# PSUM bank-set rotation for the output-projection ("wo") groups of the hybrid decoder step

A Trainium2 kernel in raw Bass, reviewed for correctness before it was run.

## The reference

~~~python
import math, functools
import jax, jax.numpy as jnp
from jax import lax
import numpy as np
D_MODEL = 2048
BATCH = 1
SEQ = 256
DEPTH = 1
DEC_BATCH = 8
DEC_SEQ = 4
PAST_LEN = 256
PAGE_SIZE = 128
GDN_HEADS = 8
GDN_DK = 128
GDN_DV = 128
GDN_CONV = 4
GDN_CHUNK = 64
GDN_QK_W = GDN_HEADS * GDN_DK
GDN_V_W = GDN_HEADS * GDN_DV
DSA_HEADS = 8
DSA_KV_HEADS = 2
DSA_HEAD_DIM = 128
IDX_HEADS = 8
IDX_DIM = 64
IDX_SCALE = IDX_HEADS ** -0.5 * IDX_DIM ** -0.5
DSA_TOPK = 256
Q_BLOCK = 128
ROPE_THETA = 500000.0
ROPE_FRACTION = 4
D_FF = 5632
FFN_CONV = 3
NORM_EPS = 1e-6
kernel_name = "hybrid_gdn_dsa_convffn_decode_step"
def _in_sizes():
    return (2 * GDN_QK_W + GDN_V_W, GDN_V_W, GDN_HEADS, GDN_HEADS,
            DSA_HEADS * DSA_HEAD_DIM, DSA_KV_HEADS * DSA_HEAD_DIM, DSA_KV_HEADS * DSA_HEAD_DIM,
            IDX_HEADS * IDX_DIM, IDX_DIM, IDX_HEADS, D_MODEL, D_MODEL)
def _split_cols(y):
    cuts, acc = [], 0
    for s in _in_sizes()[:-1]:
        acc += s
        cuts.append(acc)
    return jnp.split(y, cuts, axis=-1)
def _rmsnorm(x, g):
    xf = x.astype(jnp.float32)
    y = xf * lax.rsqrt(jnp.mean(xf * xf, axis=-1, keepdims=True) + NORM_EPS)
    return (y * g.astype(jnp.float32)).astype(x.dtype)
def _l2norm(x):
    xf = x.astype(jnp.float32)
    return xf * lax.rsqrt(jnp.sum(xf * xf, axis=-1, keepdims=True) + NORM_EPS)
def _partial_rotary(x, pos):
    d = x.shape[-1]
    rot = d // ROPE_FRACTION
    half = rot // 2
    inv_freq = ROPE_THETA ** (-jnp.arange(half, dtype=jnp.float32) * (2.0 / rot))
    ang = pos.astype(jnp.float32)[:, None] * inv_freq[None, :]
    cos = jnp.cos(ang)[:, None, :]
    sin = jnp.sin(ang)[:, None, :]
    xf = x.astype(jnp.float32)
    x1, x2 = xf[..., :half], xf[..., half:rot]
    out = jnp.concatenate([x1 * cos - x2 * sin, x2 * cos + x1 * sin, xf[..., rot:]], axis=-1)
    return out.astype(x.dtype)
def _causal_dwconv(x, buf, w):
    width = w.shape[0]
    t = x.shape[1]
    xx = jnp.concatenate([buf.astype(x.dtype), x], axis=1)
    y = xx[:, 0:t] * w[0]
    for i in range(1, width):
        y = y + xx[:, i:i + t] * w[i]
    return y, xx[:, -(width - 1):]
def _gated_delta_chunked(q, k, v, g, beta, s0):
    f32 = jnp.float32
    B, T, H, DK = q.shape
    DV = v.shape[-1]
    C = min(GDN_CHUNK, T)
    n = -(-T // C)
    pad = n * C - T
    def prep(a):
        a = a.astype(f32)
        a = jnp.pad(a, [(0, 0), (0, pad)] + [(0, 0)] * (a.ndim - 2))
        a = a.reshape((B, n, C) + a.shape[2:])
        a = jnp.moveaxis(a, 3, 2)
        return jnp.moveaxis(a, 1, 0)
    q, k, v, g, beta = prep(q), prep(k), prep(v), prep(g), prep(beta)
    gc = jnp.cumsum(g, axis=-1)
    incl = jnp.tril(jnp.ones((C, C), bool))
    strict = jnp.tril(jnp.ones((C, C), bool), -1)
    decay = jnp.exp(jnp.where(incl, gc[..., :, None] - gc[..., None, :], -jnp.inf))
    kk = jnp.einsum('nbhcd,nbhjd->nbhcj', k, k)
    a_mat = jnp.where(strict, beta[..., :, None] * kk * decay, 0.0)
    lhs = a_mat + jnp.eye(C, dtype=f32)
    rhs = jnp.concatenate([beta[..., None] * v, (beta * jnp.exp(gc))[..., None] * k], axis=-1)
    sol = lax.linalg.triangular_solve(lhs, rhs, left_side=True, lower=True, unit_diagonal=True)
    u_v, w_k = sol[..., :DV], sol[..., DV:]
    qk = jnp.einsum('nbhcd,nbhjd->nbhcj', q, k) * decay
    q_dec = q * jnp.exp(gc)[..., None]
    k_end = k * jnp.exp(gc[..., -1:] - gc)[..., None]
    g_end = jnp.exp(gc[..., -1])
    def step(S, xs):
        u_v_i, w_k_i, qk_i, q_dec_i, k_end_i, g_end_i = xs
        u = u_v_i - jnp.einsum('bhck,bhkv->bhcv', w_k_i, S)
        o = jnp.einsum('bhck,bhkv->bhcv', q_dec_i, S) + jnp.einsum('bhcj,bhjv->bhcv', qk_i, u)
        S = S * g_end_i[..., None, None] + jnp.einsum('bhck,bhcv->bhkv', k_end_i, u)
        return S, o
    s_fin, o = lax.scan(step, s0.astype(f32), (u_v, w_k, qk, q_dec, k_end, g_end))
    o = jnp.moveaxis(o, 0, 1)
    o = jnp.moveaxis(o, 2, 3).reshape(B, n * C, H, DV)[:, :T]
    return o, s_fin
def _gather_rows(x, idx):
    return jax.vmap(lambda xb, ib: xb[ib])(x, idx)
def _indexer_topk(iq, iw, ik, pos_q, pos_k, topk):
    rel = jax.nn.relu(jnp.einsum('bqhd,bkd->bqhk', iq.astype(jnp.float32), ik.astype(jnp.float32)))
    score = jnp.einsum('bqhk,bqh->bqk', rel, iw.astype(jnp.float32) * IDX_SCALE)
    causal = pos_k[None, None, :] <= pos_q[None, :, None]
    score = jnp.where(causal, score, -jnp.inf)
    _, idx = lax.top_k(score, topk)
    valid = jnp.take(pos_k, idx) <= pos_q[None, :, None]
    return idx, valid
def _attend_selected(q, k_sel, v_sel, valid):
    B, Tq, H, HD = q.shape
    KV = k_sel.shape[-2]
    qg = q.reshape(B, Tq, KV, H // KV, HD).astype(jnp.float32)
    s = jnp.einsum('bqkgd,bqjkd->bqkgj', qg, k_sel.astype(jnp.float32)) * (HD ** -0.5)
    s = jnp.where(valid[:, :, None, None, :], s, -jnp.inf)
    p = jax.nn.softmax(s, axis=-1)
    o = jnp.einsum('bqkgj,bqjkd->bqkgd', p.astype(v_sel.dtype), v_sel)
    return o.reshape(B, Tq, H * HD)
def _dsa_prompt(q, k, v, iq, ik, iw, pos):
    B, T = q.shape[:2]
    topk = min(DSA_TOPK, T // 4)
    def block(i):
        s = i * Q_BLOCK
        sl = lambda a: lax.dynamic_slice_in_dim(a, s, Q_BLOCK, axis=1)
        pos_q = lax.dynamic_slice_in_dim(pos, s, Q_BLOCK)
        idx, valid = _indexer_topk(sl(iq), sl(iw), ik, pos_q, pos, topk)
        return _attend_selected(sl(q), _gather_rows(k, idx), _gather_rows(v, idx), valid)
    o = lax.map(block, jnp.arange(T // Q_BLOCK))
    return jnp.moveaxis(o, 0, 1).reshape(B, T, -1)
def _dsa_sample(q, k, v, iq, ik, iw, pos, cache_k, cache_v, cache_idx_k, page_table):
    DB, Ts = q.shape[:2]
    page = cache_k.shape[1]
    past = page_table.shape[1] * page
    ik_past = cache_idx_k[page_table].reshape(DB, past, IDX_DIM)
    ik_all = jnp.concatenate([ik_past.astype(ik.dtype), ik], axis=1)
    L = past + Ts
    topk = min(DSA_TOPK, L // 4)
    idx, valid = _indexer_topk(iq, iw, ik_all, pos, jnp.arange(L), topk)
    in_past = (idx < past)[..., None, None]
    pidx = jnp.minimum(idx, past - 1)
    phys = jax.vmap(lambda pt, ib: pt[ib // page])(page_table, pidx)
    off = pidx % page
    nidx = jnp.clip(idx - past, 0, Ts - 1)
    k_sel = jnp.where(in_past, cache_k[phys, off].astype(k.dtype), _gather_rows(k, nidx))
    v_sel = jnp.where(in_past, cache_v[phys, off].astype(v.dtype), _gather_rows(v, nidx))
    return _attend_selected(q, k_sel, v_sel, valid)
def _layer(x, c, pos, gdn_buf, gdn_s0, ffn_buf, attend, p):
    B, T, _ = x.shape
    ada = jnp.dot(jax.nn.silu(c), p["w_ada"]) + p["b_ada"]
    sh1, sc1, gt1, sh2, sc2, gt2 = jnp.split(ada[:, None, :], 6, axis=-1)
    h = _rmsnorm(x, p["g_norm1"]) * (1.0 + sc1) + sh1
    (qkv_raw, z, a_raw, b_raw, dq, dk, dv, iq, ik, iw, gate_gdn, gate_dsa) = _split_cols(jnp.dot(h, p["w_in"]))
    qkv, gdn_buf_new = _causal_dwconv(qkv_raw, gdn_buf, p["w_gdn_conv"])
    qkv = jax.nn.silu(qkv)
    gq, gk, gv = jnp.split(qkv, [GDN_QK_W, 2 * GDN_QK_W], axis=-1)
    gq = _l2norm(gq.reshape(B, T, GDN_HEADS, GDN_DK)) * (GDN_DK ** -0.5)
    gk = _l2norm(gk.reshape(B, T, GDN_HEADS, GDN_DK))
    gv = gv.reshape(B, T, GDN_HEADS, GDN_DV)
    log_alpha = -jnp.exp(p["a_log"].astype(jnp.float32)) * jax.nn.softplus(
        a_raw.astype(jnp.float32) + p["dt_bias"].astype(jnp.float32))
    beta = jax.nn.sigmoid(b_raw.astype(jnp.float32))
    o_gdn, s_new = _gated_delta_chunked(gq, gk, gv, log_alpha, beta, gdn_s0)
    o_gdn = _rmsnorm(o_gdn.astype(x.dtype), p["g_gdn_norm"]) * jax.nn.silu(z.reshape(B, T, GDN_HEADS, GDN_DV))
    o_gdn = o_gdn.reshape(B, T, GDN_V_W)
    dq = _partial_rotary(dq.reshape(B, T, DSA_HEADS, DSA_HEAD_DIM), pos)
    dk = _partial_rotary(dk.reshape(B, T, DSA_KV_HEADS, DSA_HEAD_DIM), pos)
    dv = dv.reshape(B, T, DSA_KV_HEADS, DSA_HEAD_DIM)
    iq = _partial_rotary(iq.reshape(B, T, IDX_HEADS, IDX_DIM), pos)
    ik = _partial_rotary(ik[:, :, None, :], pos)[:, :, 0, :]
    o_dsa = attend(dq, dk, dv, iq, ik, iw, pos)
    mix = (jax.nn.sigmoid(gate_gdn) * jnp.dot(o_gdn, p["w_gdn_out"])
           + jax.nn.sigmoid(gate_dsa) * jnp.dot(o_dsa, p["w_dsa_out"]))
    x = x + gt1 * jnp.dot(mix, p["w_o"])
    h2 = _rmsnorm(x, p["g_norm2"]) * (1.0 + sc2) + sh2
    u, ffn_buf_new = _causal_dwconv(jnp.dot(h2, p["w_up"]), ffn_buf, p["w_ffn_conv"])
    u_gate, u_val = jnp.split(u + p["b_ffn_conv"], 2, axis=-1)
    x = x + gt2 * jnp.dot(jax.nn.silu(u_gate) * u_val, p["w_down"])
    return x, (dk, dv, ik, s_new.astype(gdn_s0.dtype), gdn_buf_new, ffn_buf_new)
def setup_inputs(seed: int = 0) -> dict:
    key = jax.random.key(seed)
    ks = jax.random.split(key, 40)
    f32 = jnp.float32
    n_pages = PAST_LEN // PAGE_SIZE
    n_used = DEC_BATCH * n_pages
    n_pool = n_used + n_used // 4
    in_cols = sum(_in_sizes())
    conv_w = 2 * GDN_QK_W + GDN_V_W
    L = DEPTH
    def nrm(k, shape, scale):
        return jax.random.normal(k, shape, f32) * scale
    page_table = jax.random.permutation(ks[0], n_pool)[:n_used].reshape(DEC_BATCH, n_pages).astype(jnp.int32)
    dt = jnp.exp(jax.random.uniform(ks[1], (L, GDN_HEADS), f32, math.log(1e-3), math.log(1e-1)))
    dt_bias = dt + jnp.log(-jnp.expm1(-dt))
    a_log = jnp.log(jax.random.uniform(ks[2], (L, GDN_HEADS), f32, 1.0, 16.0))
    return {
        "x_prompt": nrm(ks[3], (BATCH, SEQ, D_MODEL), 1.0),
        "x_sample": nrm(ks[4], (DEC_BATCH, DEC_SEQ, D_MODEL), 1.0),
        "c_prompt": nrm(ks[5], (BATCH, D_MODEL), 1.0),
        "c_sample": nrm(ks[6], (DEC_BATCH, D_MODEL), 1.0),
        "cache_k": nrm(ks[7], (L, n_pool, PAGE_SIZE, DSA_KV_HEADS, DSA_HEAD_DIM), 1.0),
        "cache_v": nrm(ks[8], (L, n_pool, PAGE_SIZE, DSA_KV_HEADS, DSA_HEAD_DIM), 1.0),
        "cache_idx_k": nrm(ks[9], (L, n_pool, PAGE_SIZE, IDX_DIM), 1.0),
        "page_table": page_table,
        "state_gdn": nrm(ks[10], (L, DEC_BATCH, GDN_HEADS, GDN_DK, GDN_DV), 0.1),
        "state_gdn_conv": nrm(ks[11], (L, DEC_BATCH, GDN_CONV - 1, conv_w), 1.0),
        "state_ffn_conv": nrm(ks[12], (L, DEC_BATCH, FFN_CONV - 1, 2 * D_FF), 1.0),
        "w_ada": nrm(ks[13], (L, D_MODEL, 6 * D_MODEL), 0.5 * D_MODEL ** -0.5),
        "b_ada": nrm(ks[14], (L, 6 * D_MODEL), 0.02),
        "g_norm1": 1.0 + nrm(ks[15], (L, D_MODEL), 0.02),
        "w_in": nrm(ks[16], (L, D_MODEL, in_cols), D_MODEL ** -0.5),
        "w_gdn_conv": nrm(ks[17], (L, GDN_CONV, conv_w), GDN_CONV ** -0.5),
        "a_log": a_log,
        "dt_bias": dt_bias,
        "g_gdn_norm": 1.0 + nrm(ks[18], (L, GDN_DV), 0.02),
        "w_gdn_out": nrm(ks[19], (L, GDN_V_W, D_MODEL), GDN_V_W ** -0.5),
        "w_dsa_out": nrm(ks[20], (L, DSA_HEADS * DSA_HEAD_DIM, D_MODEL), (DSA_HEADS * DSA_HEAD_DIM) ** -0.5),
        "w_o": nrm(ks[21], (L, D_MODEL, D_MODEL), D_MODEL ** -0.5),
        "g_norm2": 1.0 + nrm(ks[22], (L, D_MODEL), 0.02),
        "w_up": nrm(ks[23], (L, D_MODEL, 2 * D_FF), D_MODEL ** -0.5),
        "w_ffn_conv": nrm(ks[24], (L, FFN_CONV, 2 * D_FF), FFN_CONV ** -0.5),
        "b_ffn_conv": nrm(ks[25], (L, 2 * D_FF), 0.02),
        "w_down": nrm(ks[26], (L, D_FF, D_MODEL), D_FF ** -0.5),
        "g_final": 1.0 + nrm(ks[27], (D_MODEL,), 0.02),
    }
def reference(x_prompt, x_sample, c_prompt, c_sample, cache_k, cache_v, cache_idx_k, page_table,
              state_gdn, state_gdn_conv, state_ffn_conv, w_ada, b_ada, g_norm1, w_in, w_gdn_conv,
              a_log, dt_bias, g_gdn_norm, w_gdn_out, w_dsa_out, w_o, g_norm2, w_up, w_ffn_conv,
              b_ffn_conv, w_down, g_final):
    layer_params = dict(w_ada=w_ada, b_ada=b_ada, g_norm1=g_norm1, w_in=w_in, w_gdn_conv=w_gdn_conv,
                        a_log=a_log, dt_bias=dt_bias, g_gdn_norm=g_gdn_norm, w_gdn_out=w_gdn_out,
                        w_dsa_out=w_dsa_out, w_o=w_o, g_norm2=g_norm2, w_up=w_up,
                        w_ffn_conv=w_ffn_conv, b_ffn_conv=b_ffn_conv, w_down=w_down)
    B, T, _ = x_prompt.shape
    Ts = x_sample.shape[1]
    dtp = x_prompt.dtype
    past = page_table.shape[1] * cache_k.shape[2]
    pos_p = jnp.arange(T)
    pos_s = past + jnp.arange(Ts)
    conv_w = 2 * GDN_QK_W + GDN_V_W
    h_p, h_s = x_prompt, x_sample
    outs_p, outs_s = [], []
    for l in range(DEPTH):
        p = {name: arr[l] for name, arr in layer_params.items()}
        h_p, st_p = _layer(h_p, c_prompt, pos_p,
                           jnp.zeros((B, GDN_CONV - 1, conv_w), dtp),
                           jnp.zeros((B, GDN_HEADS, GDN_DK, GDN_DV), dtp),
                           jnp.zeros((B, FFN_CONV - 1, 2 * D_FF), dtp),
                           _dsa_prompt, p)
        attend_s = functools.partial(_dsa_sample, cache_k=cache_k[l], cache_v=cache_v[l],
                                     cache_idx_k=cache_idx_k[l], page_table=page_table)
        h_s, st_s = _layer(h_s, c_sample, pos_s, state_gdn_conv[l], state_gdn[l], state_ffn_conv[l],
                           attend_s, p)
        outs_p.append(st_p)
        outs_s.append(st_s)
    y_prompt = _rmsnorm(h_p, g_final)
    y_sample = _rmsnorm(h_s, g_final)
    stk = lambda outs, i: jnp.stack([o[i] for o in outs])
    return (y_prompt, y_sample,
            stk(outs_p, 0), stk(outs_p, 1), stk(outs_p, 2), stk(outs_p, 3), stk(outs_p, 4), stk(outs_p, 5),
            stk(outs_s, 0), stk(outs_s, 1), stk(outs_s, 2), stk(outs_s, 3), stk(outs_s, 4), stk(outs_s, 5))
_drawn_inputs = setup_inputs
def setup_inputs(seed=0):
    import zlib
    import numpy as np
    out = dict(_drawn_inputs(seed))
    spreads = {}
    factors = {'g_gdn_norm': 85.588,
     'g_norm2': 8.546,
     'b_ffn_conv': 8.0,
     'g_final': 22.47,
     'cache_k': 6.388,
     'cache_v': 5.04,
     'cache_idx_k': 5.765}
    for name, (base, spread) in spreads.items():
        noise = np.random.default_rng([zlib.crc32(name.encode()), seed]).standard_normal(out[name].shape)
        drawn = base * np.exp(spread * noise) if base else spread * noise
        out[name] = __import__('jax').numpy.asarray(drawn.astype(out[name].dtype))
    for name, factor in factors.items():
        out[name] = (out[name] * factor).astype(out[name].dtype)
    return out
~~~

## The kernel before

This version passed the check below.

Parts that the change does not touch are left out, as marked.

~~~python
from contextlib import ExitStack
import numpy as np
import concourse.bass as bass
from concourse import mybir
P = 128
D_MODEL, SEQ, DB, TS = 2048, 256, 8, 4
PAGE, PAST, NPOOL = 128, 256, 20
H, DK, CONV = 8, 128, 4
QH, KV, HD = 8, 2, 128
IH, ID = 8, 64
D_FF, FCONV = 5632, 3
ROPE_THETA, EPS = 500000.0, 1e-6
NS = DB * TS
N = SEQ + NS
NC = 1 + DB
NCP = NC + NC % 2
KT = D_MODEL // P
KS, CT = 4, 2
SLOT = KS * CT * P
RAW, RAW_I, RAW_M, RAW_A = 8, 6, 7, 4
RING, RING_I, RING_M, RING_A = 4, 3, 2, 2
QKV_T, Z_T, DSA_T = 3 * H, H, 16
FT = D_FF // P
FC = 4
NCH = FT // FC
HB = 4
LV = 7
LC, BL = 5, 32
L_S = PAST + TS
TOPK_P, TOPK_S = min(256, SEQ // 4), min(256, L_S // 4)
IDX_SCALE = IH ** -0.5 * ID ** -0.5
NEG_MASK, NEG_TAKEN, BIG = -2.0e38, -3.0e38, 1.0e30
HI_S = (CONV - 1) * DB
HI_F = (FCONV - 1) * DB
V_BADA = 0
V_G1 = V_BADA + 6 * KT
V_G2 = V_G1 + KT
V_GF = V_G2 + KT
V_WC = V_GF + KT
V_WF = V_WC + CONV * QKV_T
V_BF = V_WF + FCONV * 2 * FT
V_GN = V_BF + 2 * FT
V_ALL = V_GN + 1
PHASES = [("ada1", 2 * KT // CT * (KT // KS)), ("small", KT // KS), ("dsa", DSA_T // CT * (KT // KS)), ("z", Z_T // CT * (KT // KS)),
          ("qkv", QKV_T // CT * (KT // KS)), ("ada2", 4 * KT // CT * (KT // KS)),
          ("out", (KT // CT) * (2 * (KT // KS) + 2 * (H // KS))), ("wo", KT // CT * (KT // KS)),
          ("ffn", NCH * 2 * FC // CT * (KT // KS) + (NCH - 1) * KT // CT), ("last", KT // CT)]
BASE = {}
# ... lines 49 to 52 left out
NSLOTS = _b
BASE["in"] = BASE["small"]
N_DSA, N_Z, N_QKV, N_IN = 1, 1 + DSA_T // CT, (DSA_T + Z_T) // CT, 1 + (DSA_T + Z_T + QKV_T) // CT
D_ORDER = (6, 7, 4, 5, 0, 1, 2, 3)
TURNED = (0, 1, 2, 3, 5, 6, 7, 8)
LO_TILE = (12, 13, 14, 15, 10, 11, 8, 9)
U_0 = 10
UNITS = KV + QH
ADA_GROUP = [n // 2 + (n % 2) * (KT // CT) for n in range(2 * KT // CT)]
SQUARE_AT, RMS_AT, XR_AT, PAIR_AT = 3, 7, 8, 9
SAMPLE_AT = {9: 0, 10: 1, 13: 2}
# ... lines 64 to 72 left out
NA, ND = 4 * KT // CT * (KT // KS), (KT // CT) * (2 * (KT // KS) + H // KS)
FILL = "DAADAADAADAAD" * (ND // 5)
D_GROUPS = [g for m in range(KT // CT) for g in (("gd", m, KT // KS), ("ds", m, H // KS))] + [("gg", m, KT // KS) for m in range(KT // CT)]
D_SLOTS = [(n, s) for n, (_, _, k) in enumerate(D_GROUPS) for s in range(k)]
NFILL = NA + ND
assert FILL.count("A") == NA and FILL.count("D") == ND == len(D_SLOTS)
KIND = [(k, FILL[:j].count(k)) for j, k in enumerate(FILL)]
TB = 2
AK, AS = KS // TB, KT * TB // KS
D_AT = [j for j, (k, _) in enumerate(KIND) if k == "D"]
A_LAST = [j for j, (k, i) in enumerate(KIND) if k == "A" and i % AS == AS - 1]
TURN_AT = {a + 1: g for g, a in enumerate(A_LAST)}
TURN_COL = 4 * P - CT * TB * NCP
D_LAST = {j: D_SLOTS[i][0] for j, (k, i) in enumerate(KIND) if k == "D" and D_SLOTS[i][1] == D_GROUPS[D_SLOTS[i][0]][2] - 1}
assert all(KIND[j][0] == "D" for j in TURN_AT)
BASE["mix"] = BASE["ada2"]
BASE["go"] = BASE["mix"] + NFILL
assert BASE["go"] + 2 * (KT // CT) == BASE["wo"]
PST, NTAIL = 21, 5
HALVES = (0, P // 2)
NPAIR, QST = H // 2, 22
NPOS = NPAIR * PST + NTAIL
QUAD_POS = [1 + i * (NPAIR * PST - 2) // (2 * QST) for i in range(2 * QST)]
# ... lines 96 to 102 left out
GAPS = fill_gaps()
# ... lines 104 to 116 left out
SUPERS = ((0, 4), (4, 4), (8, 3))
# ... lines 118 to 206 left out
CONST_SIZE = {"ident": P, "ones": P, "folds": TB * NCP, "fold1": NCP, "eps": 1, "nhalf": 1, "one": 1, "neg": P, "lev": (LV - LC) * P, "levc": LC * BL, "idc": BL, "own": P // BL, "neg_s": P, "lev_s": 2 * P, "pnm": NS,
# ... lines 208 to 210 left out
DEAD = ("rope", "rotm", "causal", "causal_s")
def decoder_step(nc, A, O):
    f32, f32r, i32 = mybir.dt.float32, mybir.dt.float32r, mybir.dt.int32
    ALU, ACT, AX = mybir.AluOpType, mybir.ActivationFunctionType, mybir.AxisListType
    ds = bass.ds
    ctx = ExitStack()
    with ctx:
# ... lines 218 to 274 left out
        sq1 = Place(qkv_at).take("sq1", [P, KT, N])
        cond_u = Place(qkv_at + 4 * KT * N).take("cond_u", [P, CT * P])
        cond_2 = (cond_t, cond_u)
        qkv = pl.take("qkv", [P, QKV_T, N])
        z_at = pl.at
        z = pl.take("z", [P, Z_T, N])
        dsa_at = pl.at
        do_r = Place(dsa_at).take("do_r", [P, DSA_T, N], f32r)
        sg = Place(dsa_at).take("sg", [P, KT, N])
        mix_lo = Place(dsa_at).take("mix_lo", [P, KT, N], f32r)
        dsa = pl.take("dsa", [P, DSA_T, N])
        small_at = pl.at
        ikk = pl.take("ikk", [P, N])
        sm_iw = pl.take("sm_iw", [H, N])
        rows_at = pl.at
        rows = pl.take("rows", [H, 4, N])
        tail_at = pl.at
        ip = Place(in_at)
        ccx = ip.take("ccx", [P, QKV_T, NS])
        ctmp = ip.take("ctmp", [P, QKV_T, DB])
        wk_s = Place(ip.at).take("wk_s", [P, L_S])
        wsel = Place(ip.at + 4 * 272).take("wsel", [P, 2, P])
        ctl = ip.take("ctl", [P, QKV_T, HI_S])
        cpt = ip.take("cpt", [P, QKV_T, CONV - 1])
        ik_c = Place(ip.at).take("ik_c", [P, DB // 2, L_S])
        cy = ip.take("cy", [P, 2, CT, N])
        rt = ip.take("rt", [P, CT, N])
        bias_p = ip.take("bias_p", [P, P + SEQ])
        bias_s = ip.take("bias_s", [P, L_S])
        s_p = ip.take("s_p", [P, P + SEQ])
        s_s = ip.take("s_s", [P, L_S])
        p_t = ip.take("p_t", [P, 3, P])
        stat = ip.take("stat", [P, 4, 3])
        vtok = ip.take("vtok", [P, 2, KV * HD])
        vtok_s = ip.take("vtok_s", [P, KV * HD])
        pn = ip.take("pn", [P, NS])
        pn_t = ip.take("pn_t", [P, P])
        o_n = ip.take("o_n", [P, 2, P])
        iw_t = ip.take("iw_t", [P, 2, IH])
        iwc = ip.take("iwc", [P, 2])
        top8 = ip.take("top8", [P, 3, 8])
        lhs8 = Place(ip.at).take("lhs8", [IH, 2, P])
        sc_s = ip.take("sc_s", [P, L_S])
        iq_sw = ip.take("iq_sw", [P, IH // 2, NS])
        rel_s = ip.take("rel_s", [P, 2, L_S])
        q_m = ip.take("q_m", [P, 2, P])
        assert ip.at <= qkv_at, (ip.at, qkv_at)
        jp = Place(qkv_at)
        kt_c = jp.take("kt_c", [P, DB, KV, L_S])
        wk_p = jp.take("wk_p", [P, P + SEQ])
        p_tm = jp.take("p_tm", [P, 2, 2, P])
        sc_p = jp.take("sc_p", [P, P + SEQ])
        assert jp.at <= z_at
        zp = Place(z_at)
        sm_a = zp.take("sm_a", [H, N])
        sm_b = zp.take("sm_b", [H, N])
        sm_t = zp.take("sm_t", [H, 2, N])
        rel = zp.take("rel", [P, 4, SEQ])
        assert zp.at <= dsa_at
        tp = Place(tail_at)
        v_c = tp.take("v_c", [P, DB, PAST // PAGE, KV * HD])
        iqm = tp.take("iqm", [P, 2, P])
        np_ = Place(rows_at)
        sq = np_.take("sq", [P, 2, N])
        ht_at = np_.at
        hs = Place(ht_at).take("hs", [P, KT, NS])
        np_.at += 4 * HB * N
        sq_acc = Place(np_.at).take("sq_acc", [P, 2, N])
        hf = np_.take("hf", [P, HB, SEQ])
        amul = np_.take("amul", [P, KT, NC])
        gp = Place(in_at)
        bt = gp.take("bt", [P, 2, 4, P])
        btc = Place(gp.at).take("btc", [P, LC, 4, BL])
        tt = gp.take("tt", [P, 8, P])
        dec = Place(gp.at).take("dec", [P, 4, P])
        x_p = gp.take("x_p", [P, 4, P])
        x_c = x_p[:, 0, :].rearrange("p (c n) -> p c n", c=4)
        kend = gp.take("kend", [P, 4, P])
        assert gp.at <= rest_at
        sq_ = Place(rest_at)
        sqp = sq_.take("sqp", [P, 2 * H, SEQ])
        sqs = sq_.take("sqs", [P, 2 * H, NS])
        assert sq_.at <= qkv_at
        gq = Place(tail_at)
        st = gq.take("st", [P, 2, DB, P])
        rows_q = Place(gq.at).take("rows_q", [H, 4, H, NS])
        kmask = gq.take("kmask", [P, DB, P])
        qkd = gq.take("qkd", [P, 4, P])
        o_t = gq.take("o_t", [P, 4, P])
        u_t = gq.take("u_t", [P, 2, P])
        st_p = gq.take("st_p", [P, 2, P])
        st_fin = gq.take("st_fin", [P, 2, P])
        r_1 = gq.take("r_1", [P, 2, P])
        ttc = gq.take("ttc", [P, 8, BL])
        b_c = r_1[:, 0, :].rearrange("p (c n) -> p c n", c=4)
        nv_1 = gq.take("nv_1", [P, 2, P])
        gs = Place(dead_at)
        kv_s = gs.take("kv_s", [P, 2, P])
        kq_b = gq.take("kq_b", [P, 4, DB, 2 * TS])
        e_s = Place(gs.at).take("e_s", [P, P])
        x_s = gs.take("x_s", [P, P])
        qkd_s = gs.take("qkd_s", [P, P])
        ks_0 = Place(gs.at).take("ks_0", [P, 2, P])
        bt_s = gs.take("bt_s", [P, 2, P])
        tt_s = gs.take("tt_s", [P, 2, P])
        nv_s = gs.take("nv_s", [P, P])
        ks_1 = gs.take("ks_1", [P, 2, P])
        ks_2 = Place(gs.at).take("ks_2", [P, 2, P])
        r_s = gs.take("r_s", [P, P])
        u_s = gs.take("u_s", [P, P])
        ks_h = (ks_0, ks_1, ks_2, Place(gs.at).take("ks_3", [P, 2, P]))
        o_s = gs.take("o_s", [P, P])
        junk = gs.take("junk", [P, P])
        nv_0 = gs.take("nv_0", [P, 2, P])
        assert gs.at <= dead_end, (gs.at, dead_end)
        nv = [nv_0[:, 0, :], nv_0[:, 1, :], nv_1[:, 0, :], nv_1[:, 1, :]]
        NT = 2 * H + 2
        sm = Place(small_at)
        tb = sm.take("tb", [P, 8, NT])
        ln_t = sm.take("ln_t", [P, 2, NT])
        ik_t = sm.take("ik_t", [P, NT])
        fb = sm.take("fb", [P, 2, DB])
        eend = sm.take("eend", [P, H * DB + 2 * H])
        em = sm.take("em", [H, 2, H])
        ssq = sm.take("ssq", [P, 4])
        rsq = sm.take("rsq", [P, 4])
        ssq_s = sm.take("ssq_s", [P, 1])
        rsq_s = sm.take("rsq_s", [P, 1])
        assert sm.at <= rows_at
        T_GC, T_B, T_E, T_F, T_N, T_C, T_D, T_NE = range(8)
        t_q = lambda q, s: tb[:, q, 2 * H + s:2 * H + s + 1]
        t_p = lambda q, u, ch: tb[:, q, (ch % 2) * H + 2 * u + ch // 2:(ch % 2) * H + 2 * u + ch // 2 + 1]
        gc_q = lambda s: rows[:, 3, 0:2 * P].rearrange("p (q n) -> p q n", q=2)[:, s, :]
        rows_m = rows[:, 1:3, 0:SEQ]
        mix = Place(qkv_at + 2 * H * N * 4).take("mix_hi", [P, KT, N], f32r)
        fa = Place(qkv_at)
        act_hi = fa.take("act_hi", [P, 4 * FC, N], f32r)
        act_lo = fa.take("act_lo", [P, 4 * FC, N], f32r)
        assert fa.at <= dsa_at
        fp = Place(dsa_at)
        y_g = fp.take("y_g", [P, CT, N])
        y_v = fp.take("y_v", [P, CT, N])
        ftl = fp.take("ftl", [P, 2 * FT, HI_F])
        fpt = fp.take("fpt", [P, 2 * FT, FCONV - 1])
        assert fp.at <= rows_at
        fh = Place(np_.at)
        hcx = fh.take("hcx", [P, 2 * FT, NS])
        htmp = Place(ht_at).take("htmp", [P, 2 * FT, DB])
        for q_ in (pl, gq, tp, fh):
            assert q_.at <= nc.sbuf_usable_end, (q_.at, nc.sbuf_usable_end)
        bank = [ctx.enter_context(nc.psum_tensor(f"bank{i}", [P, 512], f32)) for i in range(8)]
        hs_p = bank[2][:, :].rearrange("p (k n) -> p k n", k=KT)
        def sem(name):
            return ctx.enter_context(nc.semaphore(name))
        raw_in = [sem(f"raw_in{i}") for i in range(RAW)]
        raw_free = [sem(f"raw_free{i}") for i in range(RAW)]
        hi_ready = sem("hi_ready")
        lo_ready = sem("lo_ready")
        ring_free = sem("ring_free")
        cond_cp = sem("cond_cp")
        cond_done = sem("cond_done")
        grp_free = [sem(f"grp_free{i}") for i in range(4)]
        c_in = sem("c_in")
        const_in, x_in, out_done = sem("const_in"), sem("x_in"), sem("out_done")
        x_back = [sem("x_back0"), sem("x_back1")]
        c_ready = sem("c_ready")
        sq_ready, sq_used, ssq_ready, rs_ready = sem("sq_ready"), sem("sq_used"), sem("ssq_ready"), sem("rs_ready")
        xr_ready, sq_sum = sem("xr_ready"), sem("sq_sum")
        x_in2 = sem("x_in2")
        h_t, h_hi_ready, h_lo_ready = sem("h_t"), sem("h_hi_ready"), sem("h_lo_ready")
        hs_t, hs_hi, hs_lo = sem("hs_t"), sem("hs_hi"), sem("hs_lo")
        conv_w, conv_y, conv_used, conv_z = sem("conv_w"), sem("conv_y"), sem("conv_used"), sem("conv_z")
        small_done = sem("small_done")
        row_dve, row_act = sem("row_dve"), sem("row_act")
        G = {n: sem("gdn_" + n) for n in (
            "pe rq tr sq ssq ln rowm e dec kend nv t bt xs us s1c r1 o rs root on ot og oh ol spout").split()}
        Q = {n: sem("quad_" + n) for n in "pe kqv e dec nv t bt xs ksc r us o rs root on up og oh ol".split()}
        sin, sout = [sem("quad_sin0"), sem("quad_sin1")], [sem("quad_sout0"), sem("quad_sout1")]
        g_steps = ["bc", "kt", "vt"] + [f"{n}{l}" for l in range(LV) for n in ("x", "dt")] + ["u0", "s1", "ks", "u1", "s2"]
        g_pe = lambda u, what: len(g_steps) * u + g_steps.index(what) + 1
        q_steps = ["kt", "vt", "x0", "dt0", "x1", "dt1", "kss", "", "", "", "kt2", "u", "oc", "ss"] + 7 * [""] + ["ot"]
        q_pe = lambda s, what, n=0: len(q_steps) * s + q_steps.index(what) + 1 + n
        ada_free, pd_done, mix_part, mix_cast = sem("ada_free"), sem("pd_done"), sem("mix_part"), sem("mix_cast")
        X = {n: sem("dsa_" + n) for n in (
            "load raw rot rotd v l8 iwt iwd sw idx rel acc iqm sidx srel ssc newk ikl kvl vt vtd clr qm "
            "s m p pn pt ptm pts o on ot end outd").split()}
        g_sig, mix_done = sem("g_sig"), sem("mix_done")
        x_done = sem("x_done")
        tap_done, tap_used, y_done, sil_done = sem("tap_done"), sem("tap_used"), sem("y_done"), sem("sil_done")
        act_done, act_hi_done, act_ready, down_done = sem("act_done"), sem("act_hi_done"), sem("act_ready"), sem("down_done")
        hist_in, hist_z = sem("hist_in"), sem("hist_z")
        y_ready = sem("y_ready")
        used = [0] * 4
        gbase = {}
        for name, groups, sets in (("ada1", KT // CT, 2), ("in", N_IN, 2), ("go", KT // CT, 4), ("wo", KT // CT, 3),
                                   ("up0", 16, 2), ("dn0", 8, 2), ("up1", 16, 2), ("dn1", 8, 2), ("up2", 12, 2), ("dn2", 8, 2)):
            gbase[name] = list(used)
            for s_ in range(sets):
                used[s_] += (groups - s_ + sets - 1) // sets
        def grp(name, sets, g, i=0, per=0):
            if name == "go":
                return (g + 1) % sets, gbase[name][(g + 1) % sets] + g // sets
            return g % sets, gbase[name][g % sets] + g // sets + i * (per // sets)
        stretches, uses = [], [0] * RAW
        for first, end, size in ((0, BASE["in"], RAW), (BASE["in"], BASE["ada2"], RAW_I), (BASE["mix"], BASE["go"], RAW_M), (BASE["go"], NSLOTS, RAW)):
            stretches.append((first, end, size, list(uses)))
            for s_ in range(end - first):
                uses[s_ % size] += 1
        def raw_at(name, j, i=0, per=0):
            s_ = BASE[name] + j
            first, _, size, before = next(t for t in stretches if t[0] <= s_ < t[1])
            return (s_ - first) % size, before[(s_ - first) % size] + (s_ - first) // size + i * (per // size)
        def wait_group(eng, name, g, i=0, per=0):
            if name == "go":
                j, per_j = 2 * g + 1, 2 * per
            elif name == f"dn{len(SUPERS) - 1}":
                j, per_j = last_down(g, SUPERS[-1][1] - 1), 0
            elif name[:2] == "dn":
                k = SUPERS[int(name[2])][1]
                j, per_j = k * g + k - 1, k * per
            else:
                j, per_j = 4 * g + 3, 4 * per
            r, use = raw_at(name, j, i, per_j)
            eng.wait_ge(raw_free[r], use + 2)
        def split_at(name, j, i=0, per=0):
            if name == "in":
                return j % RING_I, j
            if name == "mix":
                return (KIND[j][1] + 1) % RING_M, 4 * N_IN + KIND[j][1]
            s_ = BASE[name] + j
            return (s_ + RING - 1) % RING, s_ - BASE["in"] - NA + i * per
        assert BASE["go"] % RING == 0 and 4 * N_IN % RING_I == 1 and ND % RING_M == 0
        def freed(name, j):
            if name == "in":
                return 1 + RING - RING_I
            if name == "mix":
                return 1 + RING - RING_M if KIND[j][1] else RING - RING_M
            return 3 if (name, j) == ("go", 1) else 1
        def raw_of(name, r):
            return raw_m[r] if name == "mix" else raw[r]
        def rest_in(name, r):
            return rest_m[r] if name == "mix" else rest[r]
        def wait_fill(eng, j):
            r, use = raw_at("mix", j)
            eng.wait_ge(raw_free[r], use + 2)
        def turned_tiles(m):
            n = TURNED[m]
            if n == 0:
                return [(ikk[:, :], 0)], 1
            t = 2 * D_ORDER[n - N_DSA]
            return [(dsa[:, t + c, :], c) for c in range(CT)], 1 if t >= QH + 2 * KV else 0
        block = ctx.enter_context(nc.Block())
        @block.sync
        def _(sp):
            def load(r, use, slot):
                sp.wait_ge(raw_free[r], use + 1)
                sp.dma_start(raw[r].rearrange("p k c -> p (k c)"),
                             A["stream"][ds(slot, 1), :, :].rearrange("s p n -> (s p) n")).then_inc(raw_in[r], 16)
            def load_one(r, use, at, ring=raw):
                sp.wait_ge(raw_free[r], use + 1)
                sp.dma_start(ring[r].rearrange("p k c -> p (k c)"), A["stream"][at, :, :]).then_inc(raw_in[r], 16)
            def load_rows(r, use, at, k):
                sp.wait_ge(raw_free[r], use + 1)
                sp.dma_start(raw_m[r].rearrange("p (g k) c -> p g (k c)", g=TB),
                             A["stream"][ds(at, TB, step=KT // KS), :, k * AK * CT * P:(k + 1) * AK * CT * P].rearrange("s p n -> p s n")).then_inc(raw_in[r], 16)
            def page_of(k):
                b, g = divmod(k, PAST // PAGE)
                return b, g, sp.value_load(ptab[0:1, k:k + 1], min_val=0, max_val=NPOOL - 1)
            def gather_ik(k):
                b, g, pid = page_of(k)
                u = ID * (b % 2)
                sp.dma_start(ik_c[u:u + ID, b // 2, PAGE * g:PAGE * (g + 1)],
                              A["cik"][ds(pid, 1), :, :].rearrange("s p n -> (s p) n")).then_inc(X["ikl"], 16)
            def gather_kv(k):
                b, g, pid = page_of(k)
                sp.dma_start(kt_c[:, b, :, PAGE * g:PAGE * (g + 1)],
                              A["ck"][ds(pid, 1), :, :].rearrange("s p (k n) -> (s p) k n", k=KV)).then_inc(X["kvl"], 16)
                sp.dma_start(v_c[:, b, g, :],
                              A["cv"][ds(pid, 1), :, :].rearrange("s p n -> (s p) n")).then_inc(X["kvl"], 16)
            for n, (first, end, size, before) in enumerate(stretches):
                if n == 0:
                    for j in range(BASE["in"]):
                        r, use = raw_at("ada1", j)
                        load_one(r, use, ada_slot(j))
                        if j in (9, 13):
                            k0, done = (0, x_in) if j == 9 else (KT // 2, x_in2)
                            sp.dma_start(x[:, k0:k0 + KT // 2, :].rearrange("p k n -> p (k n)"),
                                         A["x"][:, k0 * N:(k0 + KT // 2) * N]).then_inc(done, 16)
                    continue
                if n == 1:
                    for j in range(4 * N_IN):
                        r, use = raw_at("in", j)
                        load_one(r, use, in_slot(j))
                        if j == RAW_I - 1:
                            sp.dma_start(consts[:, CONST_1:], A["consts"][:, CONST_1:]).then_inc(const_in, 16)
                        if j == RAW_I:
                            sp.wait_ge(X["load"], 16)
                        if 0 <= j - RAW_I < 8:
                            gather_ik(2 * (j - RAW_I))
                            gather_ik(2 * (j - RAW_I) + 1)
                        if 0 <= j - RAW_I - 8 < 16:
                            gather_kv(j - RAW_I - 8)
                    continue
                if n == 2:
                    after = {GAPS[QUAD_POS[s * QST + 6 + hq]][0]: (s, hq) for s in range(2) for hq in range(4)}
                    for j in range(NFILL):
                        if j - RAW_M in after:
                            s, hq = after[j - RAW_M]
                            sp.wait_ge(Q["pe"], q_pe(s, "kss", hq))
                            sp.dma_start(st[:, hq % 2, :, :].rearrange("p b n -> p (b n)"),
                                         A["state"][4 * s + (hq + 2) % 4, :, :]).then_inc(sin[hq % 2], 16)
                        r, use = raw_at("mix", j)
                        if j == 5:
                            sp.wait_ge(ring_free, RING + 4 * N_IN - 1)
                        if j == 6:
                            sp.wait_ge(raw_free[5], raw_at("mix", 5)[1] + 1)
                        if KIND[j][0] == "A":
                            load_rows(r, use, mix_slot(j), KIND[j][1] % TB)
                        else:
                            load_one(r, use, mix_slot(j), raw_m)
                    continue
                if n == 3:
                    for j in range(BASE["ffn"] - BASE["go"]):
                        r, use = raw_at("go", j)
                        if j == 5:
                            last = max(k for k in range(NFILL) if raw_at("mix", k)[0] == 6)
                            sp.wait_ge(raw_free[6], raw_at("mix", last)[1] + 2)
                            sp.wait_ge(G["pe"], g_pe(NPAIR - 1, "s2"))
                        load_one(r, use, go_slot(j) if j < 2 * (KT // CT) else BASE["go"] + j)
                    continue
                loops = (end - first) // size
                with sp.Fori(0, loops) as i:
                    for r in range(size):
                        load(r, i + before[r], i * size + (first + r))
                for r in range(end - first - loops * size):
                    load(r, before[r] + loops, first + loops * size + r)
            for j, at in enumerate(ffn_slots()):
                r, use = raw_at("ffn", j)
                load_one(r, use, at)
            for part, (k0, k1) in enumerate(((0, 5), (5, 10), (10, 14), (14, KT))):
                sp.wait_ge(y_ready, k1)
                sp.dma_start(O["y"][:, k0 * N:k1 * N], x[:, k0:k1, :].rearrange("p k n -> p (k n)")).then_inc(out_done, 16)
            sp.wait_ge(out_done, 16 * (7 + 4))
            sp.wait_ge(G["spout"], 16 * NPAIR)
            for m in range(2):
                sp.wait_ge(sout[m], 16 * H // 2)
        @block.gpsimd
        def _(pool):
            for r in range(RAW):
                pool.sem_inc(raw_free[r], 1)
            pool.sem_inc(ring_free, RING)
            pool.sem_inc(sq_used, 2)
            pool.sem_inc(h_lo_ready, HB)
            def lo(name, j, i=0, per=0):
                r, _ = raw_at(name, j, i, per)
                q, cnt = split_at(name, j, i, per)
                pool.wait_ge(hi_ready, cnt + 1)
                nc.gpsimd.tensor_tensor(rest_in(name, r), raw_of(name, r), w_hi[q].bitcast(f32), ALU.subtract).then_inc(lo_ready, 1)
            def run(name, first, count, per):
                with pool.Fori(0, count // per) as i:
                    for j in range(per):
                        lo(name, first + j, i, per)
            for j in range(4 * N_IN):
                lo("in", j)
            def root_of_mean(out, sums, done):
                PS = nc.gpsimd.tensor_scalar
                PS(out, sums, 1.0 / DK, EPS, ALU.mult, ALU.add)
                pool.drain()
                nc.gpsimd.tensor_tensor(out, out, cv["nhalf"].to_broadcast(out.shape), ALU.pow).then_inc(done, 1)
            for p in range(NPOS):
                if pair_at(p) and pair_at(p)[0] and pair_at(p)[1] == 3:
                    pool.wait_ge(G["rs"], pair_at(p)[0])
                    root_of_mean(rsq[:, :], ssq[:, :], G["root"])
                if quad_at(p) and quad_at(p)[1] == 15:
                    pool.wait_ge(Q["rs"], quad_at(p)[0] + 1)
                    root_of_mean(rsq_s[:, :], ssq_s[:, :], Q["root"])
                for j in GAPS[p]:
                    if KIND[j][0] == "D":
                        lo("mix", j)
                if p == NPOS - NTAIL + 1:
                    pool.wait_ge(G["rs"], NPAIR)
                    root_of_mean(rsq[:, :], ssq[:, :], G["root"])
            run("go", 0, BASE["ffn"] - BASE["go"], 8)
            for j in range(8):
                lo("ffn", j)
            run("ffn", 8, NSLOTS - BASE["ffn"] - 8, 8)
        @block.scalar
        def _(act):
            A_ = nc.scalar.activation
            act.sem_inc(conv_used, 2)
            for g_ in range(4):
                act.sem_inc(grp_free[g_], 1)
            act.dma_start(c_f[:, :, :].rearrange("p k n -> p (k n)"), A["c"]).then_inc(c_in, 16)
            act.dma_start(consts[:, 0:CONST_1], A["consts"][:, 0:CONST_1]).then_inc(const_in, 16)
            act.dma_start(vec[:, :], A["vec"]).then_inc(const_in, 16)
            act.dma_start(heads_v[:, :], A["heads_v"]).then_inc(const_in, 16)
            act.dma_start(ptab[:, :], A["ptab"]).then_inc(X["load"], 16)
            def hi(name, j, i=0, per=0):
                r, use = raw_at(name, j, i, per)
                q, cnt = split_at(name, j, i, per)
                act.wait_ge(raw_in[r], use * 16 + 16)
                act.wait_ge(ring_free, cnt + freed(name, j))
                if (name, j) == ("go", 3):
                    last = max(k for k in range(NFILL) if raw_at("mix", k)[0] == 5)
                    act.wait_ge(raw_free[5], raw_at("mix", last)[1] + 2)
# ... lines 680 to 989 left out
            for p in range(NPOS):
# ... lines 991 to 1003 left out
                for j in GAPS[p]:
                    if KIND[j][0] == "D" and KIND[j][1] + 1 < ND:
                        hi("mix", D_AT[KIND[j][1] + 1])
                    if j == NFILL - 1:
                        act.wait_ge(G["pe"], g_pe(NPAIR - 1, "s2"))
                        hi("go", 0)
                    if j in D_LAST:
                        gate_tiles(j)
            LA = 4
            for j in range(1, LA):
                hi("go", j)
            act.wait_ge(hist_z, 1)
            act.dma_start(hcx[:, :, 0:HI_F], A["ffn_hist"].rearrange("p (t n) -> p t n", t=2 * FT)).then_inc(hist_in, 16)
            for m in range(KT // CT):
                bs, _ = grp("go", 4, m)
                hi("go", LA + 2 * m)
                hi("go", LA + 2 * m + 1)
                act.wait_ge(mix_part, m + 1)
                for c in range(CT):
# ... lines 1023 to 1028 left out
            for j in range(LA, 32):
                hi("wo", j)
                if j >= 10 and j % 4 == 2:
                    for s_ in range(2):
# ... lines 1033 to 1043 left out
            AC = ACT.Copy
# ... lines 1045 to 1102 left out
        def _(dve):
            V = nc.vector
            T_, S_, STT, CP = V.tensor_tensor, V.tensor_scalar, V.scalar_tensor_tensor, V.tensor_copy
# ... lines 1106 to 1767 left out
            for m in range(KT // CT):
                bs, _ = grp("go", 4, m)
                wait_group(dve, "go", m)
                for c in range(CT):
                    T_(bank[2 * bs + c][:, 0:N], bank[2 * bs + c][:, 0:N], sg[:, CT * m + c, :], ALU.mult)
# ... lines 1773 to 1813 left out
            for g in range(KT // CT):
                bs, _ = grp("wo", 3, g)
                if g:
                    gather_squares(1, g - 1)
                wait_group(dve, "wo", g)
                if g % (KT // CT // 2) == 0:
                    dve.wait_ge(x_back[g // (KT // CT // 2)], 16)
# ... lines 1821 to 1882 left out
        def _(pe):
            MM = nc.tensor.matmul
# ... lines 1885 to 2381 left out
            for m in range(KT // CT):
                if m == 2:
                    pe.wait_ge(ada_free, NA // AS)
                if m == 3:
                    pe.wait_ge(g_sig, 2 * KT // CT)
                group("go", 4, m, 2 * m, 2, oh, ol)
            mh, ml = (lambda k: mix[:, k, :]), (lambda k: mix_lo[:, k, :])
            for g in range(KT // CT):
                group("wo", 3, g, 4 * g, 4, mh, ml, mixed=g == 0)
            gathered_part(1)
            for s_ in range(KT - CT, KT):
# ... lines 2393 to 2436 left out
def kernel(**inputs):
    import concourse.bacc as bacc
    from concourse.bass_utils import run_bass_kernel_spmd
    I = {k: np.asarray(v) for k, v in inputs.items()}
# ... lines 2441 to 2453 left out
    parts["out"] = flat(np.concatenate([slots_of(gg_w, None), slots_of(gd_w, None),
                                        slots_of(I["w_gdn_out"][0], None), slots_of(I["w_dsa_out"][0], None)], 1))
    parts["wo"] = flat(slots_of(I["w_o"][0], None))
    up, dn = slots_of(I["w_up"][0], None), slots_of(I["w_down"][0], None)
    seq = []
# ... lines 2459 to 2467 left out
    A = {
# ... lines 2469 to 2489 left out
    for name, a in A.items():
        a = np.ascontiguousarray(a)
        arrays[f"in_{name}"] = a
        aps[name] = nc.dram_tensor(f"in_{name}", a.shape, mybir.dt.from_np(a.dtype), kind="ExternalInput").ap()
    for name, shape in outs.items():
        oaps[name] = nc.dram_tensor(f"out_{name}", shape, mybir.dt.float32, kind="ExternalOutput").ap()
# ... lines 2496 to 2520 left out
~~~

## The change

The "go" groups already walk the four PSUM bank sets starting from set 1, so their last group ends in set 0. The change lets the "wo" groups start from set 1 as well. The first "wo" matmul group then takes a set that an earlier "go" group released, and does not wait for the set of the last "go" group. The tensor engine and the vector engine both get the set from `grp`, so they follow the new order together.

~~~diff
--- before.py
+++ after.py
@@ -471,9 +471,9 @@
             gbase[name] = list(used)
             for s_ in range(sets):
                 used[s_] += (groups - s_ + sets - 1) // sets
         def grp(name, sets, g, i=0, per=0):
-            if name == "go":
+            if name in ("go", "wo"):
                 return (g + 1) % sets, gbase[name][(g + 1) % sets] + g // sets
             return g % sets, gbase[name][g % sets] + g // sets + i * (per // sets)
         stretches, uses = [], [0] * RAW
         for first, end, size in ((0, BASE["in"], RAW), (BASE["in"], BASE["ada2"], RAW_I), (BASE["mix"], BASE["go"], RAW_M), (BASE["go"], NSLOTS, RAW)):
~~~

## The check

The check is the build for the chip, then a run in the instruction-level simulator with its race detector on. The run must end, and the outputs must be finite and agree with the reference within bounds. The ways it can end:

A. it passes
B. a data race: two accesses to the same memory (SBUF, PSUM or DRAM) that nothing orders, a PSUM bank conflict among them
C. a semaphore race: a wait that different increments can meet, or an increment or clear that is not ordered with a wait and can change what the wait sees
D. deadlock or hang: instructions wait on each other for ever, whether the build finds the cycle, the simulator stops, or the run times out
E. NaN or inf turns up in an output or on the way
F. wrong values: finite, but they differ from the reference by more than the check allows
G. a read of memory that was never written or still holds another tile's data, or an access out of bounds
H. the build refuses the kernel: no space, an operand or instruction that the hardware rules do not allow, or a check of the builder such as low-precision accumulation
I. the chip stops the program with an error

## The review, before the run

**What moves.** `grp` returns a bank set and the number of earlier uses of that set. For "wo" it now returns `(g + 1) % sets` and `gbase[name][(g + 1) % sets] + g // sets`, with 8 groups over 3 sets. The old order was 0,1,2,0,1,2,0,1. The new order is 1,2,0,1,2,0,1,2.

**Bank choice on both sides.** The vector engine takes `bs, _ = grp("wo", 3, g)`. The tensor engine calls `group("wo", 3, g, 4 * g, 4, ...)`, which has the same name and set count. Both see the same set. It stays within 0..2, so banks 6 and 7 remain outside "wo" as before.

**Arrival of results.** `wait_group` counts `raw_free` by stream slot and never reads the bank set. The weight ring, `split_at` and `raw_at` are untouched. Shapes, dtypes and numerics do not change.

**Counts inside "wo".** Each `grp_free` starts at 1 (`act.sem_inc(grp_free[g_], 1)`).
- "ada1": 8 groups, 2 sets, so 4 and 4.
- "in": `N_IN` = 1 + 8 + 4 + 12 = 25 groups, 2 sets, so 13 and 12.
- "go": 8 groups, 4 sets, so 2 each.

Hence `gbase["wo"]` is [19, 18, 2, 2]. Taking the natural wait of use + 1, against that initial credit:
- Set 1 serves g = 0, 3, 6 with uses 18, 19, 20, so waits 19, 20, 21. Nineteen increments exist once "go" has released the set.
- Set 2 serves g = 1, 4, 7 with uses 2, 3, 4, so waits 3, 4, 5.
- Set 0 serves g = 2, 5 with uses 19, 20, so waits 20, 21.

Each wait matches the releases before it. "wo" itself neither stalls nor overwrites a live bank.

**Counts after "wo".** This is the place that deserves the least trust. The bookkeeping loop was not changed:

`used[s_] += (groups - s_ + sets - 1) // sets`

It assumes group g lands in set g % sets. For "wo" it adds 3, 3 and 2 to sets 0, 1 and 2, giving `gbase["up0"]` = [22, 21, 4, 2]. The rotated order really uses the sets 2, 3 and 3 times. Set 0 is booked once too often and set 2 once too seldom.

The rotation of "go" never showed this, because 8 groups over 4 sets give 2 uses to each set in any rotation. 8 is not a multiple of 3.

The first "up0" group takes set 0 with use 22, so the tensor engine needs `grp_free[0]` >= 23. The increments are 1 + 4 + 13 + 2 + 2 = 22, and the last of them comes from "wo" g = 5. The twenty-third could only come from evacuating that same "up0" group. The wait can never be met.

Set 1 is consistent: 1 + 4 + 12 + 2 + 3 = 22 against a wait of 22. The surplus on set 2 helps nobody, because "up*" and "dn*" have two sets and use only 0 and 1.

**Consequence.** The tensor engine stops before its first up-projection matmul. Weights are then no longer freed, so the streaming and splitting engines run out of ring slots. The vector engine waits in `wait_group`, and `sp.wait_ge(y_ready, k1)` never passes. This is a circular wait.

**Could the shortage be hidden?** The release and the body of `group` are in left-out lines. A release that did not use `bs`, or a wait looser by one, would avoid the stall. The first would contradict the per-set counting. The second would have allowed a bank to be overwritten before its release in the version that passed.

**Race before the stall.** The new order changes which set is used last: set 2 in place of set 1. `hs_p` lives in bank 2, so its hidden ordering matters a little. Set 1 is now finished earlier than before, so this looks safe.

Chances: A 3%, B 2%, C 1%, D 91%, E 0.5%, F 1%, G 0.5%, H 0.5%, I 0.5%.

Forecast: D

## The result

The version deadlocked.

~~~text
DeadlockException: Deadlock detected!
simulate(): machine quiescent with 10 timeline(s) still parked — deadlock:
  core 0 I-1529: parked on SemWait { wait: SyncWait { sync_type: semaphore, id: 108, ant_name: Some("raw_free0"), wait_mode: sem_ge_imm, wait_value: Some(63), wait_reg: None }, receive_overhead_ns: 0 }
  core 0 I-18135: parked on SemWait { wait: SyncWait { sync_type: semaphore, id: 121, ant_name: Some("grp_free0"), wait_mode: sem_ge_imm, wait_value: Some(23), wait_reg: None }, receive_overhead_ns: 12 }
  core 0 I-21358: parked on SemWait { wait: SyncWait { sync_type: semaphore, id: 111, ant_name: Some("raw_free3"), wait_mode: sem_ge_reg, wait_value: None, wait_reg: Some("DVE_tmp_7455") }, receive_overhead_ns: 11 }
  core 0 I-2499: parked on SemWait { wait: SyncWait { sync_type: semaphore, id: 116, ant_name: Some("hi_ready"), wait_mode: sem_ge_imm, wait_value: Some(233), wait_reg: None }, receive_overhead_ns: 35 }
  core 0 I-2501: parked on DeviceAcquire { device: Engine { engine: Pool, component: WAIT_STAGE }, role: OTHER, parts: DeviceParts { mask: 65535, mode: 0 } }
  core 0 I-2503: parked on DeviceAcquire { device: Engine { engine: Pool, component: WAIT_STAGE }, role: OTHER, parts: DeviceParts { mask: 65535, mode: 0 } }
  core 0 I-2505: parked on DeviceAcquire { device: Engine { engine: Pool, component: WAIT_STAGE }, role: OTHER, parts: DeviceParts { mask: 65535, mode: 0 } }
  core 0 I-2507: parked on DeviceAcquire { device: Engine { engine: Pool, component: WAIT_STAGE }, role: OTHER, parts: DeviceParts { mask: 65535, mode: 0 } }
  core 0 I-4024: parked on SemWait { wait: SyncWait { sync_type: semaphore, id: 118, ant_name: Some("ring_free"), wait_mode: sem_ge_imm, wait_value: Some(233), wait_reg: None }, receive_overhead_ns: 8 }
  core 0 I-4026: parked on DeviceAcquire { device: Engine { engine: Activation, component: WAIT_STAGE }, role: OTHER, parts: DeviceParts { mask: 65535, mode: 0 } }
  Core 0: DVE waits for PE, PE waits for DVE.
  The program has branches, so an instruction said to be still to come may never run.
  Core 0: DVE is stuck at I-21358 (FusedRegOps, just before kernel.py:1836): raw_free3 (Sem111) is 62 and must be >= 63. PE I-18255 (Matmult, kernel.py:1932) would add 1, but comes 100 instructions after I-18135, where PE is stuck; 12 more instructions would add to it.
[cut]
~~~

## The repair

A later version passed the same check. Against the failing version:

~~~diff
--- before.py
+++ after.py
@@ -464,19 +464,19 @@
         act_done, act_hi_done, act_ready, down_done = sem("act_done"), sem("act_hi_done"), sem("act_ready"), sem("down_done")
         hist_in, hist_z = sem("hist_in"), sem("hist_z")
         y_ready = sem("y_ready")
         used = [0] * 4
         gbase = {}
         for name, groups, sets in (("ada1", KT // CT, 2), ("in", N_IN, 2), ("go", KT // CT, 4), ("wo", KT // CT, 3),
                                    ("up0", 16, 2), ("dn0", 8, 2), ("up1", 16, 2), ("dn1", 8, 2), ("up2", 12, 2), ("dn2", 8, 2)):
             gbase[name] = list(used)
             for s_ in range(sets):
-                used[s_] += (groups - s_ + sets - 1) // sets
+                used[(s_ + (name in ("go", "wo"))) % sets] += (groups - s_ + sets - 1) // sets
         def grp(name, sets, g, i=0, per=0):
             if name in ("go", "wo"):
                 return (g + 1) % sets, gbase[name][(g + 1) % sets] + g // sets
             return g % sets, gbase[name][g % sets] + g // sets + i * (per // sets)
         stretches, uses = [], [0] * RAW
         for first, end, size in ((0, BASE["in"], RAW), (BASE["in"], BASE["ada2"], RAW_I), (BASE["mix"], BASE["go"], RAW_M), (BASE["go"], NSLOTS, RAW)):
             stretches.append((first, end, size, list(uses)))
             for s_ in range(end - first):
                 uses[s_ % size] += 1
~~~

## Why

**The fault.** Two places must agree on how often each PSUM bank set is used. `grp` gives a group its set and its use number. The loop above it books how many uses each phase adds, and `gbase` hands those totals to the next phase. The change altered only the first place:

`if name in ("go", "wo"):`

The booking still assumed that group g lands in set `g % sets`:

`used[s_] += (groups - s_ + sets - 1) // sets`

**The arithmetic.** Uses booked before "wo" are 4 + 13 + 2 = 19 for set 0, 4 + 12 + 2 = 18 for set 1, and 2 each for sets 2 and 3. For 8 groups over 3 sets the loop adds 3, 3, 2 to sets 0, 1, 2. The rotated groups really use sets 1,2,0,1,2,0,1,2, which is 2, 3, 3.

So `gbase["up0"]` reads [22, 21, 4, 2], while the true uses are [21, 21, 5, 2]. The first "up0" group takes set 0 with use 22 and waits for 23. `grp_free0` holds 1 initial credit plus 21 releases, which is 22. The tool shows `grp_free0` with a wait value of 23.

**The cycle, in code order.** PE is stuck at I-18135, before the first up-projection group. DVE is stuck at I-21358 because "raw_free3 (Sem111) is 62 and must be >= 63".

- Through "go" and "wo", raw slot 3 has 8 + 17 + 30 + 6 = 61 uses. With its initial credit that gives 62, so every use of that slot through "wo" was released.
- Slot 3 of the first "up0" group has use 61, and `wait_group` asks for `use + 2` = 63.
- The increment DVE needs comes from PE I-18255, 100 instructions after I-18135.
- PE needs one more release of set 0, and the tool says "PE waits for DVE".

**The other parked engines follow.**
- `hi_ready` and `ring_free` at 233 belong to ffn slot 4. Four splits are ready and none has been consumed.
- `raw_free0` at 63 is the sync engine waiting to load ffn slot 8 over slot 0.

**The repair.** One line changes:

`used[(s_ + (name in ("go", "wo"))) % sets] += (groups - s_ + sets - 1) // sets`

For "wo" it adds 3, 3, 2 to sets 1, 2, 0. `gbase["up0"]` becomes [21, 21, 5, 2] and the first "up0" wait becomes 22, exactly the release by "wo" g = 5. This cures the fault. The wait still requires every earlier release of set 0, so no guard was loosened.

The `"go"` part of the new expression changes no number, because 8 groups over 4 sets give 2 each under any rotation. The other lines of that diff are context.

**Not settled.** The lines that increment `grp_free` and the body of `group` are left out, and the tool text is cut. That DVE itself makes the missing release rests on the tool's summary. `BASE["up0"]` is also left out; the slot counts fit it being the start of the ffn phase.

## On a chip

A chip would very likely hang as well: the program asks `grp_free0` for a 23rd count that nothing can supply before that wait passes. The Trainium skill page "Debugging Trainium Hangs" names unsatisfiable semaphore waits as a cause of kernel hangs and describes the execution timeout that follows. This rests on that page and on the counts in the code; it was not run on a chip.

## The review in hindsight

The forecast was right, and the deciding step was to carry the counts past "wo" into the phase after it. Inside "wo" every wait matches its releases, so a review of the changed phase alone would have passed the version. The review compared the booked 3, 3, 2 with the real 2, 3, 3 and derived a wait of 23 against 22 increments. The wait of 23 is the value the tool printed. It also explained why the same rotation of "go" had been harmless.

One detail can be made more exact. `sp.wait_ge(y_ready, k1)` indeed never passes, because the sync engine does not get that far: it is parked earlier on `raw_free0` at 63, while loading ffn weights. The review's remark that the streaming engines run out of ring slots covers this, and the verdict does not depend on it.

## What to carry to other kernels

When a change alters which slot or bank set a group takes, find every place that counts uses of that slot and recompute it, in the phases that follow as well as in the changed one. A rotation leaves the per-slot totals alone only when the number of groups is a multiple of the number of slots. Here 8 over 4 hid the mismatch and 8 over 3 exposed it. For each slot, compare its first wait in a later phase with the sum of the initial credit and all earlier releases.
